# A change to a kernel

A Trainium2 kernel in Tile for eight cores. Each change is traced through the code before it is run; then its result is given, and at the end why.

## The inputs

From the reference program:

~~~python
D_MODEL = 1024
BATCH = 1
SEQ = 1024
DEPTH = 1
ATT_HEADS = 8
ATT_HEAD_DIM = 64
ATT_WIDTH = ATT_HEADS * ATT_HEAD_DIM
Q_BLOCK = 128
FORGET_BIAS_CENTER = 2.0
GM_GROUPS = 4
GM_GROUP_DIM = 128
GM_WIDTH = GM_GROUPS * GM_GROUP_DIM
GM_CHUNK = 128
PEER_HEADS = 8
PEER_KEY_DIM = 256
PEER_HALF = PEER_KEY_DIM // 2
N_KEYS = 128
N_EXPERTS = N_KEYS * N_KEYS
PEER_TOPK = 16
PEER_TOK_BLOCK = 128
IN_COLS = 3 * ATT_WIDTH + ATT_HEADS + 2 * GM_WIDTH + 2 * D_MODEL
SPLIT_POINTS = (ATT_WIDTH, 2 * ATT_WIDTH, 3 * ATT_WIDTH, 3 * ATT_WIDTH + ATT_HEADS,
                3 * ATT_WIDTH + ATT_HEADS + 2 * GM_WIDTH,
                3 * ATT_WIDTH + ATT_HEADS + 2 * GM_WIDTH + D_MODEL)
EPS = 1e-6
kernel_name = "fox_gmlp_peer_adaln_hybrid"
_drawn_inputs = setup_float32
def setup_float32(seed: int = 0) -> dict:
    key = jax.random.key(0)
    ks = jax.random.split(key, 20)
    nrm = jax.random.normal
    L, D = DEPTH, D_MODEL
    return {
        "x": nrm(ks[0], (BATCH, SEQ, D), jnp.float32),
        "c": nrm(ks[1], (BATCH, D), jnp.float32),
        "w_mod": nrm(ks[2], (L, D, 6 * D), jnp.float32) * (0.5 * D ** -0.5),
        "b_mod": nrm(ks[3], (L, 6 * D), jnp.float32) * 0.02,
        "norm1_g": 1.0 + 0.05 * nrm(ks[4], (L, D), jnp.float32),
        "w_in": nrm(ks[5], (L, D, IN_COLS), jnp.float32) * D ** -0.5,
        "b_forget": FORGET_BIAS_CENTER + 0.5 * nrm(ks[6], (L, ATT_HEADS), jnp.float32),
        "ln_v_g": 1.0 + 0.05 * nrm(ks[7], (L, GM_WIDTH), jnp.float32),
        "w_spatial": nrm(ks[8], (L, GM_GROUPS, GM_CHUNK, GM_CHUNK), jnp.float32) * GM_CHUNK ** -0.5,
        "b_spatial": 1.0 + 0.1 * nrm(ks[9], (L, GM_GROUPS, GM_CHUNK), jnp.float32),
        "w_branch_a": nrm(ks[10], (L, ATT_WIDTH, D), jnp.float32) * ATT_WIDTH ** -0.5,
        "w_branch_b": nrm(ks[11], (L, GM_WIDTH, D), jnp.float32) * GM_WIDTH ** -0.5,
        "w_out": nrm(ks[12], (L, D, D), jnp.float32) * D ** -0.5,
        "norm2_g": 1.0 + 0.05 * nrm(ks[13], (L, D), jnp.float32),
        "w_query": nrm(ks[14], (L, D, PEER_HEADS * PEER_KEY_DIM), jnp.float32) * D ** -0.5,
        "sub_keys": nrm(ks[15], (L, PEER_HEADS, 2, N_KEYS, PEER_HALF), jnp.float32) * PEER_HALF ** -0.5,
        "expert_u": nrm(ks[16], (L, N_EXPERTS, D), jnp.float32) * D ** -0.5,
        "expert_v": nrm(ks[17], (L, N_EXPERTS, D), jnp.float32) * PEER_HEADS ** -0.5,
        "final_g": 1.0 + 0.05 * nrm(ks[18], (D,), jnp.float32),
    }
def setup_float32(seed=0):
    import zlib
    import numpy as np
    out = dict(_drawn_inputs(seed))
    spreads = {}
    factors = {'b_mod': 3.358,
     'norm1_g': 4.522,
     'b_forget': 2.716,
     'ln_v_g': 8.0,
     'b_spatial': 4.318,
     'norm2_g': 14.066}
    for name, (base, spread) in spreads.items():
        noise = np.random.default_rng([zlib.crc32(name.encode()), seed]).standard_normal(out[name].shape)
        drawn = base * np.exp(spread * noise) if base else spread * noise
        out[name] = __import__('jax').numpy.asarray(drawn.astype(out[name].dtype))
    for name, factor in factors.items():
        out[name] = (out[name] * factor).astype(out[name].dtype)
    return out
def setup_inputs():
    return {k: jnp.asarray(v).astype(jnp.bfloat16) for k, v in setup_float32(0).items()}
~~~

## The kernel

This version passes the check below. Parts that the changes do not touch are left out, as marked.

~~~python
import numpy as np
import ml_dtypes
import concourse.bass as bass
from concourse import mybir
AF = mybir.ActivationFunctionType
OP = mybir.AluOpType
AX = mybir.AxisListType
F32 = mybir.dt.float32
BF16 = mybir.dt.bfloat16
I32 = mybir.dt.int32
U16 = mybir.dt.uint16
PS = bass.MemoryType.PSUM
GROUPS = [list(range(8))]
EPS = 1e-6
CORES = ("core_a", "core_b", "hbm")
TC = 16
def input_shard_spec():
    return {
        "w_mod": (None, None, CORES),
        "b_mod": (None, CORES),
        "b_forget": (None, CORES),
        "expert_u": (None, CORES, None),
        "expert_v": (None, CORES, None),
    }
def _consts():
    bf = ml_dtypes.bfloat16
    ident = np.eye(128, dtype=np.float32)
    tri = np.triu(np.ones((128, 128), np.float32))
# ... lines 29 to 34 left out
    iota = np.tile(np.arange(128, dtype=np.int32), (128, 1))
    iob = np.repeat(np.arange(128, dtype=np.float32), TC)[None, :]
    return dict(
        identb=ident.astype(bf), identf=ident, tri=tri, neg=neg.astype(bf), negt=neg.T.astype(bf),
        mask=mask, iota=iota, iob=iob.astype(bf),
    )
def kernel(tc, ins, outs):
    nc = tc.nc
    out = outs[0]
    V, A, T, G, S = nc.vector, nc.scalar, nc.tensor, nc.gpsimd, nc.sync
    KB = 1024
    pid = nc.sync.partition_id()
    cd = {k: nc.inline_tensor(np.ascontiguousarray(v), name="k_" + k) for k, v in _consts().items()}
    with (
        tc.tile_pool(name="m", bufs=1) as m,
        tc.tile_pool(name="sm", bufs=1) as sm,
        tc.tile_pool(name="psum", bufs=1, space=PS) as psum,
    ):
        def at(kb, shape, dt, name, bufs=1):
            return m.tile(shape, dt, name=name, tag=name, offset=int(kb * KB), bufs=bufs)
        def ps1(shape, dt=F32, name="ps1"):
            return psum.tile(shape, dt, name=name, tag="b1", bufs=4)
        def ps2(shape, dt=F32, name="ps2"):
            return psum.tile(shape, dt, name=name, tag="b2", bufs=2)
        identb = sm.tile([128, 128], BF16, name="identb")
        identf = sm.tile([128, 128], F32, name="identf")
        iota = sm.tile([128, 128], I32, name="iota")
        mod_cols = sm.tile([128, 48], F32, name="mod_cols")
        ng = sm.tile([128, 2, 8], BF16, name="ng")
        mhalf = sm.tile([128, 1], F32, name="mhalf")
        epst = sm.tile([128, 1], F32, name="epst")
        c_sb = sm.tile([128, 8], BF16, name="c_sb")
        bfor = sm.tile([128, 1], BF16, name="bfor")
        mask8 = sm.tile([112, 8], F32, name="mask8")
        tiles = (tc, ins, out, nc, pid, cd, at, ps1, ps2, m, sm)
        with tc.manual_schedule():
            _body(*tiles, identb, identf, iota, mod_cols, ng, mhalf, epst, c_sb, bfor, mask8)
def _body(tc, ins, out, nc, pid, cd, at, ps1, ps2, m, sm, identb, identf, iota, mod_cols, ng, mhalf, epst, c_sb, bfor,
          mask8):
    V, A, T, G, S = nc.vector, nc.scalar, nc.tensor, nc.gpsimd, nc.sync
    KB = 1024
    A.preload_act_table_set("natural_log_exp_and_others")
    S.dma_start(out=c_sb[:], in_=ins["c"][0, :].rearrange("(p k) -> p k", p=128))
    w_mod = at(90, [128, 8, 768], BF16, "w_mod")
    wmd = ins["w_mod"][0].rearrange("(p k) m -> p k m", p=128)
    S.dma_start(out=w_mod[:, 0:4], in_=wmd[:, 0:4])
    S.dma_start(out=w_mod[:, 4:8], in_=wmd[:, 4:8])
    b_mod = at(50, [1, 768], BF16, "b_mod")
    S.dma_start(out=b_mod[:], in_=ins["b_mod"][:, :])
    S.dma_start(out=identb[:], in_=cd["identb"][:, :])
    def ring(name):
        return m.tile([128, 1024], BF16, name=name, tag="ring", offset=122 * KB, bufs=8)
# ... lines 87 to 89 left out
    def xload(b):
        xt = ring("xt")
        S.dma_start(out=xt[:], in_=ins["x"][0, b * 128:(b + 1) * 128, :])
        xs.append(xt)
    def wload(c0, c1, src):
        S.dma_start(out=wall[:, :, c0:c1], in_=w_in[:, :, bass.ds(src, c1 - c0)])
# ... lines 96 to 105 left out
        A.dma_start(out=ng[:, w, :], in_=ins[nm][0, :].rearrange("(k p) -> p k", p=128))
    A.dma_start(out=bfor[:], in_=ins["b_forget"][0:1, 0:1].broadcast_to([128, 1]))
    A.dma_start(out=identf[:], in_=cd["identf"][:, :])
    tri = at(6, [128, 128], F32, "tri")
    neg = at(4, [128, 128], BF16, "neg")
    negt = at(4.25, [128, 128], BF16, "negt")
    lng = at(6.5, [128, 512], BF16, "lng")
    wsp = at(7.5, [128, 4, 128], BF16, "wsp")
    bsp = at(8.5, [128, 4, 128], BF16, "bsp")
    kn = at(10, [128, 16, 128], BF16, "kn")
    S.dma_start(out=mask8[:], in_=cd["mask"][:, :])
    S.dma_start(out=tri[:], in_=cd["tri"][:, :])
    S.dma_start(out=neg[:], in_=cd["neg"][:, :])
    S.dma_start(out=negt[:], in_=cd["negt"][:, :])
    wload(321, 449, pid * 128 + 2568)
    wload(449, 577, pid * 128 + 3592)
    S.dma_start(out=wsp[:], in_=ins["w_spatial"][0].rearrange("g t s -> t g s"))
    S.dma_start(out=lng[:], in_=ins["ln_v_g"][0:1, :].broadcast_to([128, 512]))
    S.dma_start(out=bsp[:], in_=ins["b_spatial"][0:1].broadcast_to([128, 4, 128]))
    S.dma_start(out=kn[:], in_=ins["sub_keys"][0].rearrange("h p (a j) d -> (h p a) j d", j=16))
    V.memset(mhalf[:], -0.5)
    V.memset(epst[:], EPS)
    qT = at(186.5, [112, 1024], BF16, "qT")
    kT = at(188.5, [112, 1024], BF16, "kT")
    vb = at(199.75, [128, 8, 65], BF16, "vb")
    one = sm.tile([128, 128], F32, name="one")
    lf = sm.tile([128, 9], F32, name="lf")
    cp = sm.tile([128, 88], BF16, name="cp")
    mp = sm.tile([128, 112], BF16, name="mp")
# ... lines 135 to 142 left out
    sc = sm.tile([128, 8], F32, name="sc")
    sil = sm.tile([128, 8], BF16, name="sil")
# ... lines 145 to 153 left out
    for j in range(2):
        V.tensor_tensor(mrow[:, j * 384:(j + 1) * 384], pms[j][:], b_mod[:, j * 384:(j + 1) * 384], OP.add)
    mod8 = at(56, [8, 768], F32, "mod8")
    with tc.collective(replica_groups=GROUPS, shared_outs=[mod8[:]], sems=1) as cc:
        inc = cc.remote_dma_broadcast_einops(
            mod8[:], mrow[:], remote_sem=cc.sems[0], repeat="R p f -> S (R p) f")
        cc.wait_inc(cc.sems[0], inc, acquire=[mod8[:]])
    wb = at(138, [128, 4, 1024], BF16, "wb")
    S.dma_start(out=wb[:], in_=ins["w_branch_b"][0].rearrange("(k p) m -> p k m", p=128))
    wa = at(90, [128, 4, 1024], BF16, "wa")
    S.dma_start(out=wa[:], in_=ins["w_branch_a"][0].rearrange("(k p) m -> p k m", p=128))
    x_own = at(180.5, [128, 1024], BF16, "x_own")
    S.dma_start(out=x_own[:], in_=ins["x"][0, bass.ds(pid * 128, 128), :])
    wo = at(106, [128, 8, 1024], BF16, "wo")
    S.dma_start(out=wo[:], in_=ins["w_out"][0].rearrange("(k p) m -> p k m", p=128))
    mdram = nc.dram_tensor("mod_scratch", [8, 768], F32)
    mflat = mdram[:, :].rearrange("r f -> (r f)")
    S.dma_start(out=mdram[:, :], in_=mod8[:])
    xT = at(74, [128, 8, 1024], BF16, "xT")
    ssq = sm.tile([128, 8], F32, name="ssq")
    rst = sm.tile([128, 8], F32, name="rst")
    a1 = sm.tile([128, 8], F32, name="a1")
    a2 = sm.tile([128, 8], F32, name="a2")
    shb = sm.tile([128, 8, 2], BF16, name="shb")
# ... lines 178 to 196 left out
    rhl = sm.tile([128, 8, 2], BF16, name="rhl")
    V.tensor_copy(rhl[:, :, 0], rst[:])
    V.tensor_tensor(rhl[:, :, 1], rst[:], rhl[:, :, 0], OP.subtract)
    V.scalar_tensor_tensor(a2[:], mod_cols[:, 32:40], 1.0, ng[:, 1, :], OP.add, OP.mult)
    for k in range(8):
        A.activation(wm[:, k, 193:321], wall[:, k, 193:321], AF.Copy, scale=a1[:, k:k + 1])
    for k in range(8):
        G.tensor_scalar(wm[:, k, 321:577], wall[:, k, 321:577], a1[:, k:k + 1], None, OP.mult)
    pbv = ps1([128, 65], name="pbv")
    for k in range(8):
        for w in range(2):
            T.matmul(pbv[:], shb[:, k, w:w + 1].broadcast_to([128, 128]), wall[:, k, 128:193],
                     start=k + w == 0, stop=k + w == 8)
    pbq = ps1([128, 2], name="pbq")
    for k in range(8):
        T.matmul(pbq[:], wall[:, k, 0:128], shb[:, k, :], start=k == 0, stop=k == 7)
    vbias = sm.tile([128, 65], F32, name="vbias")
    biasq = sm.tile([128, 1], F32, name="biasq")
    bias3 = sm.tile([128, 3], F32, name="bias3")
    bq8 = sm.tile([128, 1], F32, name="bq8")
    fbias = sm.tile([128, 1], F32, name="fbias")
# ... lines 218 to 231 left out
    def qkmm(h):
        pq = ps1([128, 512], name="pq")
        for k in range(8):
            T.matmul(pq[:], wm[:, k, 0:128], xT[:, k, h * 512:(h + 1) * 512], start=k == 0, stop=k == 7)
        pqs.append(pq)
    qkmm(0)
    vt = at(195, [128, 8, 65], F32, "vt")
    fl = sm.tile([128, 8], F32, name="fl")
    nab = sm.tile([128, 8], F32, name="nab")
    lex = sm.tile([128, 8], F32, name="lex")
# ... lines 242 to 255 left out
    def qk_evac(h):
        hs = slice(h * 512, (h + 1) * 512)
        qk = at(170.5, [128, 512], F32, "qk", bufs=2)
        V.tensor_tensor(qk[:], pqs[h][:], rb[:, hs], OP.mult)
        A.activation(qT[0:64, hs], qk[0:64, :], AF.Identity, scale=0.125, bias=bq8[0:64, :])
        A.activation(kT[0:64, hs], qk[64:128, :], AF.Identity, bias=biasq[64:128, :])
    zs = at(164.5, [128, 8, 128], BF16, "zs")
    zg = at(166.5, [128, 8, 2, 128], BF16, "zg")
    def zmm(n, h):
        pz = ps1([128, 512], name="pz")
        for k in range(8):
            T.matmul(pz[:], wm[:, k, 193 + n * 128:321 + n * 128], xT[:, k, h * 512:(h + 1) * 512],
                     start=k == 0, stop=k == 7)
        return pz
    zts = {}
    def zcopy(h, pz):
        zts[h] = at(66 + 2 * h, [128, 512], F32, "zt0%d" % h)
        A.copy(zts[h][:], pz[:])
    def zevac(n, h, pz):
        zt = at(70, [128, 512], F32, "zt", bufs=2)
        V.tensor_tensor(zt[:], pz[:], rb[:, h * 512:(h + 1) * 512], OP.mult)
        A.activation(zg[:, h * 4:(h + 1) * 4, n - 1, :], zt[:].rearrange("p (b t) -> p b t", b=4), AF.Identity,
                     bias=bias3[:, n:n + 1])
    r1 = sm.tile([128, 8], F32, name="r1")
    r2 = sm.tile([128, 8], F32, name="r2")
    V.tensor_copy(cp[:, 64:72], pc[:])
    V.tensor_tensor(r1[:], pc[:], cp[:, 64:72], OP.subtract)
    V.tensor_copy(cp[:, 72:80], r1[:])
    V.tensor_tensor(r2[:], r1[:], cp[:, 72:80], OP.subtract)
    V.tensor_copy(cp[:, 80:88], r2[:])
    qk_evac(0)
    pz00 = zmm(0, 0)
    pct = ps1([88, 128], BF16, name="pct")
    T.transpose(pct[:], cp[:], identb[:])
    def cumrows(hf):
        ms = slice(4 * hf, 4 * hf + 4)
        V.tensor_tensor(kT[64:88, hf * 512:(hf + 1) * 512].rearrange("p (b k) -> p b k", b=4),
                        pct[64:88, :].unsqueeze(1).broadcast_to([24, 4, 128]),
                        mask8[64:88, ms].unsqueeze(2).broadcast_to([24, 4, 128]), OP.mult)
    cumrows(0)
    pbc = ps1([128, 3, 2], name="pbc")
    for n, c0 in enumerate((193, 321, 449)):
        for k in range(8):
            T.matmul(pbc[:, n, :], wall[:, k, c0:c0 + 128], shb[:, k, :], start=k == 0, stop=k == 7)
    qk_evac(1)
    V.tensor_reduce(bias3[:], pbc[:], AX.X, OP.add)
    mxs = sm.tile([128, 8], F32, name="mxs")
    mres = sm.tile([128, 8], F32, name="mres")
    pT = at(190.5, [128, 36, 128], BF16, "pT")
    off = {}
    o = 0
    for hf in range(2):
        for j in range(4 * hf + 4):
            off[hf, j] = o
            o += hf * 4 + 4 - max(j, hf * 4)
    def smm(i):
        n = (i + 1) * 128
        sp = ps2([128, 1024], name="sp")
        for c0 in range(0, n, 512):
            c1 = min(n, c0 + 512)
            last = c1 == n
            T.matmul(sp[:, c0:c1], qT[0:88, i * 128:n], kT[0:88, c0:c1], start=True, stop=not last)
            if last:
                T.matmul(sp[:, i * 128:n], identb[:], neg[:], start=False, stop=True)
        return sp
    def smx(i, sp):
        V.tensor_reduce(mxs[:, i:i + 1], sp[:, 0:(i + 1) * 128], AX.X, OP.max, negate=True)
    def mparts(hf):
        ms = slice(4 * hf, 4 * hf + 4)
        V.tensor_copy(mp[:, 96 + 4 * hf:100 + 4 * hf], mxs[:, ms])
        V.tensor_tensor(mres[:, ms], mxs[:, ms], mp[:, 96 + 4 * hf:100 + 4 * hf], OP.subtract)
        V.tensor_copy(mp[:, 104 + 4 * hf:108 + 4 * hf], mres[:, ms])
        pmt = ps1([112, 128], BF16, name="pmt")
        T.transpose(pmt[:], mp[:], identb[:])
        return pmt
    def mrows(hf, pmt):
        V.tensor_tensor(qT[96:112, hf * 512:hf * 512 + 512].rearrange("p (b k) -> p b k", b=4),
                        pmt[96:112, :].unsqueeze(1).broadcast_to([16, 4, 128]),
                        mask8[96:112, 4 * hf:4 * hf + 4].unsqueeze(2).broadcast_to([16, 4, 128]), OP.mult)
    def pexp(hf, j):
        q0 = max(j * 128, hf * 512)
        n = hf * 512 + 512 - q0
        st_ = ps1([128, 512], name="st_")
        diag = j >= 4 * hf
        T.matmul(st_[:, 0:n], kT[:, j * 128:(j + 1) * 128], qT[:, q0:q0 + n], start=True, stop=not diag)
        if diag:
            T.matmul(st_[:, 0:128], identb[:], negt[:], start=False, stop=True)
        o = off[hf, j]
        A.activation(pT[:, o:o + n // 128, :], st_[:, 0:n].rearrange("p (b q) -> p b q", q=128), AF.Exp)
    yT = at(151, [128, 1024], BF16, "yT")
    def pvy(hf):
        py = ps1([128, 4, 128], name="py")
        for i in range(4 * hf, 4 * hf + 4):
            for j in range(i + 1):
                T.matmul(py[:, i % 4, 0:65], pT[:, off[hf, j] + i - max(j, 4 * hf), :], vb[:, j, :],
                         start=j == 0, stop=j == i)
        return py
    def yout(hf, py):
        rs = sm.tile([128, 4], F32, name="rs", tag="rs", bufs=2)
        ysc = at(153, [128, 4, 2, 64], BF16, "ysc", bufs=2)
        V.reciprocal(rs[:], py[:, :, 64])
        V.tensor_tensor(ysc[:], py[:, :, 0:64].unsqueeze(2).broadcast_to([128, 4, 2, 64]),
                        rs[:].unsqueeze(2).unsqueeze(3).broadcast_to([128, 4, 2, 64]), OP.mult)
        pyt = ps1([128, 4, 128], BF16, name="pyt")
        for i in range(4):
            T.transpose(pyt[:, i, :], ysc[:, i].rearrange("t w d -> t (w d)"), identb[:])
        return V.tensor_copy(yT[:, hf * 512:(hf + 1) * 512].rearrange("p (b q) -> p b q", b=4), pyt[:])
    zr = at(170.5, [128, 8, 128], BF16, "zr")
    zgr = at(172.5, [128, 8, 2, 128], BF16, "zgr")
    ya = at(102, [128, 8, 128], BF16, "ya")
    yp = at(104, [128, 4, 128], BF16, "yp")
    zcopy(0, pz00)
    A.preload_act_table_set("exp_and_others")
    for i in range(4):
        smx(i, smm(i))
    pz01 = zmm(0, 1)
    zcopy(1, pz01)
    cumrows(1)
    pmt = mparts(0)
    smx(4, smm(4))
    mrows(0, pmt)
    sp = smm(5)
    for j in range(4):
        pexp(0, j)
    smx(5, sp)
    smx(6, smm(6))
    smx(7, smm(7))
    pyA = pvy(0)
    pmt = mparts(1)
    mrows(1, pmt)
    for h in range(2):
        V.tensor_tensor(zts[h][:], zts[h][:], rb[:, h * 512:(h + 1) * 512], OP.mult)
    for j in range(4):
        pexp(1, j)
    pz10 = zmm(1, 0)
    for j in range(4, 8):
        pexp(1, j)
    yout(0, pyA)
    pyB = pvy(1)
    y_done = yout(1, pyB)
    for h in range(2):
        A.activation(zs[:, h * 4:(h + 1) * 4, :], zts[h][:].rearrange("p (b t) -> p b t", b=4), AF.Gelu_apprx_tanh,
                     bias=bias3[:, 0:1])
    zevac(1, 0, pz10)
    for n, h in ((1, 1), (2, 0), (2, 1)):
        pz = zmm(n, h)
        zevac(n, h, pz)
    rv = sm.tile([128, 1], F32, name="rv")
    with tc.collective(replica_groups=GROUPS, shared_outs=[zr[:], zgr[:], ya[:]], sems=3) as cc:
        inc1 = cc.remote_dma_broadcast_einops(
            ya[:], yT[:], remote_sem=cc.sems[1], rearrange="R p (S t) -> S p R t")
        inc0 = cc.remote_dma_broadcast_einops(
            zr[:], zs[:].rearrange("p r t -> p (r t)"), remote_sem=cc.sems[0], rearrange="R p (S f) -> S p R f")
        cc.wait_inc(cc.sems[0], inc0, acquire=[zr[:]])
        inc2 = cc.remote_dma_broadcast_einops(
            zgr[:].rearrange("p r n t -> p r (n t)"), zg[:].rearrange("p r n t -> p (r n t)"),
            remote_sem=cc.sems[2], rearrange="R p (S f) -> S p R f")
        cc.wait_inc(cc.sems[1], inc1, acquire=[ya[:]])
        cc.wait_inc(cc.sems[2], inc2, acquire=[zgr[:]])
    keysT = at(0, [128, 16, 128], BF16, "keysT")
    def keys_tr(l8):
        pk = ps1([128, 8, 128], BF16, name="pk")
        for n in range(8):
            T.transpose(pk[:, n, :], kn[:, l8 * 8 + n, :], identb[:])
        A.copy(keysT[:].rearrange("d l (a j) -> d j l a", j=16)[:, l8 * 8:l8 * 8 + 8],
               pk[:].rearrange("d j (l a) -> d j l a", a=8))
    g1row = at(176.5, [128, 1024], F32, "g1row")
    S.dma_start(out=g1row[:], in_=mflat[2048:3072].unsqueeze(0).broadcast_to([128, 1024]))
    V.tensor_scalar(g1row[:], g1row[:], 0.5, None, OP.mult)
    wsT = at(157.5, [128, 4, 128], BF16, "wsT")
    pw = ps1([128, 4, 128], BF16, name="pw")
    for g in range(4):
        T.transpose(pw[:, g, :], wsp[:, g, :], identb[:])
    V.tensor_tensor(wsT[:], pw[:], tri[:].unsqueeze(1).broadcast_to([128, 4, 128]), OP.mult)
    keys_tr(0)
    keys_tr(1)
    uT = at(10, [128, 8, 2048], BF16, "uT")
    uns = {}
    def uload(e):
        uns[e] = ring("un")
        return S.dma_start(out=uns[e][:], in_=ins["expert_u"][0, e * 128:(e + 1) * 128, :])
    def after(late, early):
        tc.add_manual_dep(late.ins, early.ins.name, mybir.DependencyInfo(
            mybir.DependencyClass.Sync, mybir.DependencyReason.DATA), reason="issue order of loads and exchanges")
    def utr(e, eng):
        pu = ps1([128, 8, 128], BF16, name="pu")
        for k in range(8):
            T.transpose(pu[:, k, :], uns[e][:, k * 128:(k + 1) * 128], identb[:])
        if eng is A:
            A.copy(uT[:, :, e * 128:(e + 1) * 128], pu[:])
        else:
            V.tensor_copy(uT[:, :, e * 128:(e + 1) * 128], pu[:])
    for e in range(8):
        d = uload(e)
        if e == 4:
            after(d, y_done)
    wqs = []
    wqd = ins["w_query"][0].rearrange("(k p) m -> p k m", p=128)
    for n in range(4):
        w = at(42 + 8 * n, [128, 2, 2048], BF16, "wq%d" % n)
        S.dma_start(out=w[:], in_=wqd[:, 2 * n:2 * n + 2])
        wqs.append(w)
    pvv = ps1([128, 4, 128], BF16, name="pvv")
    for g in range(4):
        T.transpose(pvv[:, g, :], zr[:, 4 + g, :], identb[:])
    for e in range(2):
        utr(e, A)
    st = sm.tile([128, 6], F32, name="st")
    mv = sm.tile([128, 2], F32, name="mv")
    vl = at(146, [128, 512], F32, "vl")
    vl2 = at(148, [128, 512], BF16, "vl2")
    V.bn_stats(st[:], pvv[:].rearrange("p g t -> p (g t)"))
    V.bn_aggr(mv[:], st[:])
    V.tensor_scalar(rv[:], mv[:, 1:2], EPS, None, OP.add)
    G.tensor_tensor(rv[:], rv[:], mhalf[:], OP.pow)
    V.tensor_scalar(vl[:], pvv[:].rearrange("p g t -> p (g t)"), mv[:, 0:1], rv[:], OP.subtract, OP.mult)
    V.tensor_tensor(vl2[:], vl[:], lng[:], OP.mult)
    gt = at(160.5, [128, 8, 2, 128], F32, "gt")
    for n in range(2):
        A.activation(gt[:, :, n, :], zgr[:, :, n, :], AF.Tanh, scale=0.5)
    pmx = ps1([128, 4, 128], name="pmx")
    for g in range(4):
        T.matmul(pmx[:, g, :], vl2[:, g * 128:(g + 1) * 128], wsT[:, g, :], start=True, stop=True)
    ybf = at(158.5, [128, 4, 128], F32, "ybf")
    ybT = at(149, [128, 4, 128], BF16, "ybT")
    V.tensor_tensor(ybf[:], pmx[:], bsp[:], OP.add)
    V.tensor_tensor(ybT[:], ybf[:], zr[:, 0:4, :], OP.mult)
    ma = at(186.5, [128, 8, 128], F32, "ma")
    mb = at(182.5, [128, 8, 128], F32, "mb")
    mgT = at(190.5, [128, 8, 128], BF16, "mgT")
    for w in range(2):
        V.tensor_copy(yp[64 * w:64 * w + 64], ya[64 * w:64 * w + 64].rearrange("p (n w) t -> p n w t", w=2)[:, :, w, :])
    pa = ps2([128, 8, 128], name="pa")
    for n in range(8):
        for k in range(4):
            T.matmul(pa[:, n, :], wa[:, k, n * 128:(n + 1) * 128], yp[:, k, :], start=k == 0, stop=k == 3)
    pb = ps2([128, 8, 128], name="pb")
    for n in range(8):
        for k in range(4):
            T.matmul(pb[:, n, :], wb[:, k, n * 128:(n + 1) * 128], ybT[:, k, :], start=k == 0, stop=k == 3)
    V.scalar_tensor_tensor(ma[:], gt[:, :, 0, :], 1.0, pa[:], OP.add, OP.mult)
    for n in range(0, 8, 4):
        V.scalar_tensor_tensor(mb[:, n:n + 4], gt[:, n:n + 4, 1, :], 1.0, pb[:, n:n + 4], OP.add, OP.mult)
        V.tensor_tensor(mgT[:, n:n + 4], ma[:, n:n + 4], mb[:, n:n + 4], OP.add)
    for e in range(2, 4):
        utr(e, A)
    for e in range(8, 12):
        uload(e)
    h2T = at(4, [128, 8, 128], BF16, "h2T")
    x1 = at(6, [128, 1024], F32, "x1")
    ss2 = sm.tile([128, 2], F32, name="ss2")
    rs2 = sm.tile([128, 1], F32, name="rs2")
    t1 = at(192.5, [128, 1024], F32, "t1")
    for h in range(2):
        hs = slice(h * 512, (h + 1) * 512)
        po = ps1([128, 512], name="po")
        for k in range(8):
            T.matmul(po[:], mgT[:, k, :], wo[:, k, hs], start=k == 0, stop=k == 7)
        V.tensor_tensor(t1[:, hs], po[:], g1row[:, hs], OP.mult)
        V.tensor_tensor(x1[:, hs], t1[:, hs], x_own[:, hs], OP.add)
        jk = at(164.5, [128, 512], BF16, "jk")
        A.activation(jk[:], x1[:, hs], AF.Square, accum_out=ss2[:, h:h + 1])
    for e in range(4, 10):
        utr(e, A)
        if e < 8:
            uload(e + 8)
    S.dma_start(out=iota[:], in_=cd["iota"][:, :])
    iob = at(186.5, [128, 128, TC], BF16, "iob")
    S.dma_start(out=iob[:].rearrange("p i t -> p (i t)"), in_=cd["iob"][0:1, :].broadcast_to([128, 128 * TC]))
    V.tensor_tensor(rs2[:], ss2[:, 0:1], ss2[:, 1:2], OP.add)
    V.tensor_scalar(rs2[:], rs2[:], 1.0 / 1024, EPS, OP.mult, OP.add)
    G.tensor_tensor(rs2[:], rs2[:], mhalf[:], OP.pow)
    xn2 = at(197, [128, 1024], BF16, "xn2")
    V.tensor_scalar(xn2[:], x1[:], rs2[:], None, OP.mult)
# ... lines 530 to 538 left out
    with tc.collective(replica_groups=GROUPS, shared_outs=[h2all[:]], sems=1) as cc:
        inc = cc.remote_dma_broadcast_einops(
            h2all[:].rearrange("p r k t -> p r (k t)"), h2T[:].rearrange("p k t -> p (k t)"),
            remote_sem=cc.sems[0], repeat="R p f -> S p R f")
        cc.wait_inc(cc.sems[0], inc, acquire=[h2all[:]])
    act = at(90, [128, 16, 8, 128], BF16, "act")
    units = [(e, th) for th in range(2) for e in range(16)]
    def unit(n):
        for e, th in units[:n]:
            pe = ps1([128, 4, 128], name="pe")
            for k in range(8):
                T.matmul(pe[:], uT[:, k, e * 128:(e + 1) * 128], h2all[:, th * 4:(th + 1) * 4, k, :],
                         start=k == 0, stop=k == 7)
            A.activation(act[:, e, th * 4:(th + 1) * 4, :], pe[:], AF.Gelu_apprx_tanh)
        del units[:n]
    top = at(190.5, [128, 16, 16], F32, "top")
    qhl = {}
    def query(l4):
        pq2 = ps1([128, 4, 128], name="pq2")
        for n in range(4):
            l = l4 * 4 + n
            for k in range(8):
                T.matmul(pq2[:, n, :], wqs[k // 2][:, k % 2, l * 128:(l + 1) * 128], h2T[:, k, :], start=k == 0, stop=k == 7)
        qh = at(162.5, [128, 4, 128], BF16, "qh", bufs=4)
        ql = at(166.5, [128, 4, 128], BF16, "ql", bufs=4)
        A.copy(qh[:], pq2[:])
        V.tensor_tensor(ql[:], pq2[:], qh[:], OP.subtract)
        qhl[l4] = qh, ql
    def score(l8):
        sk = at(170.5, [128, 8, 128], F32, "sk", bufs=2)
        psc = ps2([128, 8, 128], name="psc")
        for n in range(8):
            qh, ql = qhl[(l8 * 8 + n) // 4]
            T.matmul(psc[:, n, :], qh[:, n % 4, :], keysT[:, l8 * 8 + n, :], start=True, stop=False)
            T.matmul(psc[:, n, :], ql[:, n % 4, :], keysT[:, l8 * 8 + n, :], start=False, stop=True)
        V.scalar_tensor_tensor(sk[:].bitcast(I32), psc[:].bitcast(I32), -128,
                               iota[:].unsqueeze(1).broadcast_to([128, 8, 128]), OP.bitwise_and, OP.bitwise_or)
        return sk
    def topk(l8, sk):
        ls = range(8)
        for n in ls:
            V.max(top[:, l8 * 8 + n, 0:8], sk[:, n, :])
        for n in ls:
            V.match_replace(sk[:, n, :], top[:, l8 * 8 + n, 0:8], sk[:, n, :], -3e38)
        for n in ls:
            V.max(top[:, l8 * 8 + n, 8:16], sk[:, n, :])
# ... lines 585 to 587 left out
    s1 = score(1)
    topk(0, s0)
    topk(1, s1)
    for e in range(10, 16):
        utr(e, A)
    unit(8)
    top4 = top[:].rearrange("t (h p) a -> t h p a", p=2)
    it = at(191.5, [128, 16, 16], I32, "it")
    it4 = it[:].rearrange("t (h p) a -> t h p a", p=2)
# ... lines 597 to 613 left out
    m1 = sm.tile([128, 8, 8], F32, name="m1")
    m2 = sm.tile([128, 8, 8], F32, name="m2")
# ... lines 616 to 628 left out
    zz = sm.tile([128, 8], F32, name="zz")
# ... lines 630 to 665 left out
    for ch in range(2):
# ... lines 667 to 679 left out
        with tc.collective(replica_groups=GROUPS, shared_outs=[grecv[:, ch]], sems=1) as cc:
            inc = cc.remote_dma_broadcast_einops(
                grecv[:, ch].rearrange("p r i t -> p r (i t)"),
                gsend[:, ch].rearrange("p i t -> p (i t)"),
                remote_sem=cc.sems[0], rearrange="R p (S f) -> S p R f")
            cc.wait_inc(cc.sems[0], inc, acquire=[grecv[:, ch]])
    for r in range(8):
        if r == 4:
# ... lines 688 to 693 left out
        S.dma_start(out=vv1[:, n * 4:n * 4 + 4], in_=vsrc[:, n * 4:n * 4 + 4, 512:1024])
    g2row = at(170.5, [128, 1024], F32, "g2row")
    fgrow = at(174.5, [128, 1024], BF16, "fgrow")
    t2s = at(178.5, [128, 1024], F32, "t2s")
    yo = at(182.5, [128, 1024], BF16, "yo")
    sqj = at(184.5, [128, 512], BF16, "sqj")
    S.dma_start(out=g2row[:], in_=mflat[5120:6144].unsqueeze(0).broadcast_to([128, 1024]))
    S.dma_start(out=fgrow[:], in_=ins["final_g"][:].unsqueeze(0).broadcast_to([128, 1024]))
    ss3 = sm.tile([128, 3], F32, name="ss3")
    rs3 = sm.tile([128, 1], F32, name="rs3")
    chunks = ((0, 512, 26, 186.5), (512, 384, 34, 194.5), (896, 128, 40, 42))
    recvs = [at(kb, [128, 8, dn], BF16, "recv%d" % c) for c, (d0, dn, _, kb) in enumerate(chunks)]
    with tc.collective(replica_groups=GROUPS, shared_outs=[q[:] for q in recvs], sems=3) as cc:
        for c, (d0, dn, pkb, _) in enumerate(chunks):
            vvd, v0 = (vv0, d0) if d0 < 512 else (vv1, d0 - 512)
            part = at(pkb, [128, 8, dn], BF16, "part%d" % c)
            for r in range(8):
                po2 = ps1([128, dn], name="po2")
                for e in range(16):
                    T.matmul(po2[:], act[:, e, r, :], vvd[:, e, v0:v0 + dn], start=e == 0, stop=e == 15)
                A.copy(part[:, r, :], po2[:])
            inc = cc.remote_dma_broadcast_einops(
                recvs[c][:], part[:].rearrange("p s d -> p (s d)"), remote_sem=cc.sems[c],
                rearrange="R p (S d) -> S p R d")
            cc.wait_inc(cc.sems[c], inc, acquire=[recvs[c][:]])
            cs = slice(d0, d0 + dn)
            red = at(176.5, [128, dn], F32, "red%d" % c)
            V.tensor_reduce(red[:], recvs[c][:].rearrange("p r d -> p d r"), AX.X, OP.add)
            V.tensor_tensor(t2s[:, cs], red[:], g2row[:, cs], OP.mult)
            V.tensor_tensor(x1[:, cs], x1[:, cs], t2s[:, cs], OP.add)
            A.activation(sqj[:, 0:dn], x1[:, cs], AF.Square, accum_out=ss3[:, c:c + 1])
            V.tensor_tensor(t2s[:, cs], x1[:, cs], fgrow[:, cs], OP.mult)
    V.tensor_reduce(rs3[:], ss3[:], AX.X, OP.add)
    V.tensor_scalar(rs3[:], rs3[:], 1.0 / 1024, EPS, OP.mult, OP.add)
    G.tensor_tensor(rs3[:], rs3[:], mhalf[:], OP.pow)
    yas = [at(74 + 4 * n, [128, 8, 256], BF16, "yall%d" % n) for n in range(4)]
    V.tensor_scalar(yo[:, 0:256], t2s[:, 0:256], rs3[:], None, OP.mult)
    A.activation(yo[:, 256:512], t2s[:, 256:512], AF.Copy, scale=rs3[:])
    V.tensor_scalar(yo[:, 512:1024], t2s[:, 512:1024], rs3[:], None, OP.mult)
    with tc.collective(replica_groups=GROUPS, shared_outs=[y[:] for y in yas], sems=4) as cc:
# ... lines 734 to 736 left out
        for n in range(4):
            cc.wait_inc(cc.sems[n], incs[n], acquire=[yas[n][:]])
    for n in range(4):
        S.dma_start(out=out[0].rearrange("(r p) d -> p r d", p=128)[:, :, n * 256:(n + 1) * 256], in_=yas[n][:])
~~~

## The check

Each version is built for the chip and then run in the instruction-level simulator with its race detector on. The run must end, and the outputs must be finite and agree with the reference within bounds. A version can fail by a data race, a semaphore race, a deadlock, NaN or inf, wrong values, a read of memory that it has not written, or a refusal by the build. The simulator fills memory that was never written with NaN and refuses most reads of bytes that still belong to an earlier tile. Tile gives a tile its slot at its first write; tiles of one tag take their slots in the order in which the code first writes them, while other ready work may be reordered; a deadlock over slots is found when the kernel is built.

## Change 1, to the kernel above

~~~diff
--- before.py
+++ after.py
@@ -158,17 +158,6 @@
         inc = cc.remote_dma_broadcast_einops(
             mod8[:], mrow[:], remote_sem=cc.sems[0], repeat="R p f -> S (R p) f")
         cc.wait_inc(cc.sems[0], inc, acquire=[mod8[:]])
-    wb = at(138, [128, 4, 1024], BF16, "wb")
-    S.dma_start(out=wb[:], in_=ins["w_branch_b"][0].rearrange("(k p) m -> p k m", p=128))
-    wa = at(90, [128, 4, 1024], BF16, "wa")
-    S.dma_start(out=wa[:], in_=ins["w_branch_a"][0].rearrange("(k p) m -> p k m", p=128))
-    x_own = at(180.5, [128, 1024], BF16, "x_own")
-    S.dma_start(out=x_own[:], in_=ins["x"][0, bass.ds(pid * 128, 128), :])
-    wo = at(106, [128, 8, 1024], BF16, "wo")
-    S.dma_start(out=wo[:], in_=ins["w_out"][0].rearrange("(k p) m -> p k m", p=128))
-    mdram = nc.dram_tensor("mod_scratch", [8, 768], F32)
-    mflat = mdram[:, :].rearrange("r f -> (r f)")
-    S.dma_start(out=mdram[:, :], in_=mod8[:])
     xT = at(74, [128, 8, 1024], BF16, "xT")
     ssq = sm.tile([128, 8], F32, name="ssq")
     rst = sm.tile([128, 8], F32, name="rst")
@@ -202,6 +191,46 @@
         A.activation(wm[:, k, 193:321], wall[:, k, 193:321], AF.Copy, scale=a1[:, k:k + 1])
     for k in range(8):
         G.tensor_scalar(wm[:, k, 321:577], wall[:, k, 321:577], a1[:, k:k + 1], None, OP.mult)
+    keysT = at(0, [128, 16, 128], BF16, "keysT")
+    def keys_tr(l8):
+        pk = ps1([128, 8, 128], BF16, name="pk")
+        for n in range(8):
+            T.transpose(pk[:, n, :], kn[:, l8 * 8 + n, :], identb[:])
+        A.copy(keysT[:].rearrange("d l (a j) -> d j l a", j=16)[:, l8 * 8:l8 * 8 + 8],
+               pk[:].rearrange("d j (l a) -> d j l a", a=8))
+    uT = at(10, [128, 8, 2048], BF16, "uT")
+    uns = {}
+    def uload(e):
+        uns[e] = ring("un")
+        return S.dma_start(out=uns[e][:], in_=ins["expert_u"][0, e * 128:(e + 1) * 128, :])
+    def after(late, early):
+        tc.add_manual_dep(late.ins, early.ins.name, mybir.DependencyInfo(
+            mybir.DependencyClass.Sync, mybir.DependencyReason.DATA), reason="issue order of loads and exchanges")
+    def utr(e, eng, big=False):
+        pu = (ps2 if big else ps1)([128, 8, 128], BF16, name="pu")
+        for k in range(8):
+            T.transpose(pu[:, k, :], uns[e][:, k * 128:(k + 1) * 128], identb[:])
+        if eng is A:
+            A.copy(uT[:, :, e * 128:(e + 1) * 128], pu[:])
+        elif eng is V:
+            V.tensor_copy(uT[:, :, e * 128:(e + 1) * 128], pu[:])
+        else:
+            return pu
+    for e in range(8):
+        uload(e)
+    wb = at(138, [128, 4, 1024], BF16, "wb")
+    S.dma_start(out=wb[:], in_=ins["w_branch_b"][0].rearrange("(k p) m -> p k m", p=128))
+    wa = at(90, [128, 4, 1024], BF16, "wa")
+    S.dma_start(out=wa[:], in_=ins["w_branch_a"][0].rearrange("(k p) m -> p k m", p=128))
+    x_own = at(180.5, [128, 1024], BF16, "x_own")
+    S.dma_start(out=x_own[:], in_=ins["x"][0, bass.ds(pid * 128, 128), :])
+    wo = at(106, [128, 8, 1024], BF16, "wo")
+    S.dma_start(out=wo[:], in_=ins["w_out"][0].rearrange("(k p) m -> p k m", p=128))
+    mdram = nc.dram_tensor("mod_scratch", [8, 768], F32)
+    mflat = mdram[:, :].rearrange("r f -> (r f)")
+    S.dma_start(out=mdram[:, :], in_=mod8[:])
+    g1row = at(176.5, [128, 1024], F32, "g1row")
+    S.dma_start(out=g1row[:], in_=mflat[2048:3072].unsqueeze(0).broadcast_to([128, 1024]))
     pbv = ps1([128, 65], name="pbv")
     for k in range(8):
         for w in range(2):
@@ -260,7 +289,7 @@
         A.activation(qT[0:64, hs], qk[0:64, :], AF.Identity, scale=0.125, bias=bq8[0:64, :])
         A.activation(kT[0:64, hs], qk[64:128, :], AF.Identity, bias=biasq[64:128, :])
     zs = at(164.5, [128, 8, 128], BF16, "zs")
-    zg = at(166.5, [128, 8, 2, 128], BF16, "zg")
+    zgs = [at(166.5 + 2 * n, [128, 8, 128], BF16, "zg%d" % n) for n in range(2)]
     def zmm(n, h):
         pz = ps1([128, 512], name="pz")
         for k in range(8):
@@ -274,7 +303,7 @@
     def zevac(n, h, pz):
         zt = at(70, [128, 512], F32, "zt", bufs=2)
         V.tensor_tensor(zt[:], pz[:], rb[:, h * 512:(h + 1) * 512], OP.mult)
-        A.activation(zg[:, h * 4:(h + 1) * 4, n - 1, :], zt[:].rearrange("p (b t) -> p b t", b=4), AF.Identity,
+        return A.activation(zgs[n - 1][:, h * 4:(h + 1) * 4, :], zt[:].rearrange("p (b t) -> p b t", b=4), AF.Identity,
                      bias=bias3[:, n:n + 1])
     r1 = sm.tile([128, 8], F32, name="r1")
     r2 = sm.tile([128, 8], F32, name="r2")
@@ -284,7 +313,6 @@
     V.tensor_tensor(r2[:], r1[:], cp[:, 72:80], OP.subtract)
     V.tensor_copy(cp[:, 80:88], r2[:])
     qk_evac(0)
-    pz00 = zmm(0, 0)
     pct = ps1([88, 128], BF16, name="pct")
     T.transpose(pct[:], cp[:], identb[:])
     def cumrows(hf):
@@ -293,11 +321,13 @@
                         pct[64:88, :].unsqueeze(1).broadcast_to([24, 4, 128]),
                         mask8[64:88, ms].unsqueeze(2).broadcast_to([24, 4, 128]), OP.mult)
     cumrows(0)
+    pz00 = zmm(0, 0)
     pbc = ps1([128, 3, 2], name="pbc")
     for n, c0 in enumerate((193, 321, 449)):
         for k in range(8):
             T.matmul(pbc[:, n, :], wall[:, k, c0:c0 + 128], shb[:, k, :], start=k == 0, stop=k == 7)
     qk_evac(1)
+    cumrows(1)
     V.tensor_reduce(bias3[:], pbc[:], AX.X, OP.add)
     mxs = sm.tile([128, 8], F32, name="mxs")
     mres = sm.tile([128, 8], F32, name="mres")
@@ -361,118 +391,100 @@
             T.transpose(pyt[:, i, :], ysc[:, i].rearrange("t w d -> t (w d)"), identb[:])
         return V.tensor_copy(yT[:, hf * 512:(hf + 1) * 512].rearrange("p (b q) -> p b q", b=4), pyt[:])
     zr = at(170.5, [128, 8, 128], BF16, "zr")
-    zgr = at(172.5, [128, 8, 2, 128], BF16, "zgr")
+    zgr = [at(172.5 + 2 * n, [128, 8, 128], BF16, "zgr%d" % n) for n in range(2)]
     ya = at(102, [128, 8, 128], BF16, "ya")
     yp = at(104, [128, 4, 128], BF16, "yp")
     zcopy(0, pz00)
     A.preload_act_table_set("exp_and_others")
     for i in range(4):
         smx(i, smm(i))
+    sp4, sp5 = smm(4), smm(5)
+    pmt = mparts(0)
+    smx(4, sp4)
+    mrows(0, pmt)
+    smx(5, sp5)
+    smx(6, smm(6))
+    for j in range(4):
+        pexp(0, j)
+    smx(7, smm(7))
     pz01 = zmm(0, 1)
     zcopy(1, pz01)
-    cumrows(1)
-    pmt = mparts(0)
-    smx(4, smm(4))
-    mrows(0, pmt)
-    sp = smm(5)
-    for j in range(4):
-        pexp(0, j)
-    smx(5, sp)
-    smx(6, smm(6))
-    smx(7, smm(7))
     pyA = pvy(0)
+    pus = [utr(0, None, True), utr(1, None, True)]
     pmt = mparts(1)
     mrows(1, pmt)
+    for j in range(4):
+        pexp(1, j)
+    for e in range(2):
+        V.tensor_copy(uT[:, :, e * 128:(e + 1) * 128], pus[e][:])
+    utr(2, V, True)
     for h in range(2):
         V.tensor_tensor(zts[h][:], zts[h][:], rb[:, h * 512:(h + 1) * 512], OP.mult)
-    for j in range(4):
-        pexp(1, j)
-    pz10 = zmm(1, 0)
     for j in range(4, 8):
         pexp(1, j)
+    utr(3, V, True)
     yout(0, pyA)
     pyB = pvy(1)
     y_done = yout(1, pyB)
     for h in range(2):
         A.activation(zs[:, h * 4:(h + 1) * 4, :], zts[h][:].rearrange("p (b t) -> p b t", b=4), AF.Gelu_apprx_tanh,
                      bias=bias3[:, 0:1])
-    zevac(1, 0, pz10)
-    for n, h in ((1, 1), (2, 0), (2, 1)):
-        pz = zmm(n, h)
-        zevac(n, h, pz)
-    rv = sm.tile([128, 1], F32, name="rv")
-    with tc.collective(replica_groups=GROUPS, shared_outs=[zr[:], zgr[:], ya[:]], sems=3) as cc:
-        inc1 = cc.remote_dma_broadcast_einops(
-            ya[:], yT[:], remote_sem=cc.sems[1], rearrange="R p (S t) -> S p R t")
-        inc0 = cc.remote_dma_broadcast_einops(
-            zr[:], zs[:].rearrange("p r t -> p (r t)"), remote_sem=cc.sems[0], rearrange="R p (S f) -> S p R f")
-        cc.wait_inc(cc.sems[0], inc0, acquire=[zr[:]])
-        inc2 = cc.remote_dma_broadcast_einops(
-            zgr[:].rearrange("p r n t -> p r (n t)"), zg[:].rearrange("p r n t -> p (r n t)"),
-            remote_sem=cc.sems[2], rearrange="R p (S f) -> S p R f")
-        cc.wait_inc(cc.sems[1], inc1, acquire=[ya[:]])
-        cc.wait_inc(cc.sems[2], inc2, acquire=[zgr[:]])
-    keysT = at(0, [128, 16, 128], BF16, "keysT")
-    def keys_tr(l8):
-        pk = ps1([128, 8, 128], BF16, name="pk")
-        for n in range(8):
-            T.transpose(pk[:, n, :], kn[:, l8 * 8 + n, :], identb[:])
-        A.copy(keysT[:].rearrange("d l (a j) -> d j l a", j=16)[:, l8 * 8:l8 * 8 + 8],
-               pk[:].rearrange("d j (l a) -> d j l a", a=8))
-    g1row = at(176.5, [128, 1024], F32, "g1row")
-    S.dma_start(out=g1row[:], in_=mflat[2048:3072].unsqueeze(0).broadcast_to([128, 1024]))
     V.tensor_scalar(g1row[:], g1row[:], 0.5, None, OP.mult)
-    wsT = at(157.5, [128, 4, 128], BF16, "wsT")
-    pw = ps1([128, 4, 128], BF16, name="pw")
-    for g in range(4):
-        T.transpose(pw[:, g, :], wsp[:, g, :], identb[:])
-    V.tensor_tensor(wsT[:], pw[:], tri[:].unsqueeze(1).broadcast_to([128, 4, 128]), OP.mult)
-    keys_tr(0)
-    keys_tr(1)
-    uT = at(10, [128, 8, 2048], BF16, "uT")
-    uns = {}
-    def uload(e):
-        uns[e] = ring("un")
-        return S.dma_start(out=uns[e][:], in_=ins["expert_u"][0, e * 128:(e + 1) * 128, :])
-    def after(late, early):
-        tc.add_manual_dep(late.ins, early.ins.name, mybir.DependencyInfo(
-            mybir.DependencyClass.Sync, mybir.DependencyReason.DATA), reason="issue order of loads and exchanges")
-    def utr(e, eng):
-        pu = ps1([128, 8, 128], BF16, name="pu")
-        for k in range(8):
-            T.transpose(pu[:, k, :], uns[e][:, k * 128:(k + 1) * 128], identb[:])
-        if eng is A:
-            A.copy(uT[:, :, e * 128:(e + 1) * 128], pu[:])
-        else:
-            V.tensor_copy(uT[:, :, e * 128:(e + 1) * 128], pu[:])
-    for e in range(8):
+    for e in range(8, 12):
         d = uload(e)
-        if e == 4:
+        if e == 8:
             after(d, y_done)
     wqs = []
     wqd = ins["w_query"][0].rearrange("(k p) m -> p k m", p=128)
-    for n in range(4):
+    def wqload(n):
         w = at(42 + 8 * n, [128, 2, 2048], BF16, "wq%d" % n)
-        S.dma_start(out=w[:], in_=wqd[:, 2 * n:2 * n + 2])
         wqs.append(w)
-    pvv = ps1([128, 4, 128], BF16, name="pvv")
-    for g in range(4):
-        T.transpose(pvv[:, g, :], zr[:, 4 + g, :], identb[:])
-    for e in range(2):
-        utr(e, A)
+        return S.dma_start(out=w[:], in_=wqd[:, 2 * n:2 * n + 2])
+    wqload(0)
+    rv = sm.tile([128, 1], F32, name="rv")
     st = sm.tile([128, 6], F32, name="st")
     mv = sm.tile([128, 2], F32, name="mv")
     vl = at(146, [128, 512], F32, "vl")
     vl2 = at(148, [128, 512], BF16, "vl2")
-    V.bn_stats(st[:], pvv[:].rearrange("p g t -> p (g t)"))
-    V.bn_aggr(mv[:], st[:])
-    V.tensor_scalar(rv[:], mv[:, 1:2], EPS, None, OP.add)
-    G.tensor_tensor(rv[:], rv[:], mhalf[:], OP.pow)
-    V.tensor_scalar(vl[:], pvv[:].rearrange("p g t -> p (g t)"), mv[:, 0:1], rv[:], OP.subtract, OP.mult)
-    V.tensor_tensor(vl2[:], vl[:], lng[:], OP.mult)
-    gt = at(160.5, [128, 8, 2, 128], F32, "gt")
+    wsT = at(157.5, [128, 4, 128], BF16, "wsT")
+    a2a = "R p (S f) -> S p R f"
+    with tc.collective(replica_groups=GROUPS, shared_outs=[zr[:], ya[:], zgr[0][:], zgr[1][:]], sems=4) as cc:
+        inc1 = cc.remote_dma_broadcast_einops(ya[:], yT[:], remote_sem=cc.sems[1], rearrange=a2a)
+        inc0 = cc.remote_dma_broadcast_einops(
+            zr[:], zs[:].rearrange("p r t -> p (r t)"), remote_sem=cc.sems[0], rearrange=a2a)
+        cc.wait_inc(cc.sems[0], inc0, acquire=[zr[:]])
+        zevac(1, 0, zmm(1, 0))
+        pw = ps1([128, 4, 128], BF16, name="pw")
+        for g in range(4):
+            T.transpose(pw[:, g, :], wsp[:, g, :], identb[:])
+        V.tensor_tensor(wsT[:], pw[:], tri[:].unsqueeze(1).broadcast_to([128, 4, 128]), OP.mult)
+        zevac(1, 1, zmm(1, 1))
+        inc2 = cc.remote_dma_broadcast_einops(
+            zgr[0][:], zgs[0][:].rearrange("p r t -> p (r t)"), remote_sem=cc.sems[2], rearrange=a2a)
+        pvv = ps1([128, 4, 128], BF16, name="pvv")
+        for g in range(4):
+            T.transpose(pvv[:, g, :], zr[:, 4 + g, :], identb[:])
+        V.bn_stats(st[:], pvv[:].rearrange("p g t -> p (g t)"))
+        V.bn_aggr(mv[:], st[:])
+        V.tensor_scalar(rv[:], mv[:, 1:2], EPS, None, OP.add)
+        G.tensor_tensor(rv[:], rv[:], mhalf[:], OP.pow)
+        zevac(2, 0, zmm(2, 0))
+        V.tensor_scalar(vl[:], pvv[:].rearrange("p g t -> p (g t)"), mv[:, 0:1], rv[:], OP.subtract, OP.mult)
+        V.tensor_tensor(vl2[:], vl[:], lng[:], OP.mult)
+        g_done = zevac(2, 1, zmm(2, 1))
+        cc.wait_inc(cc.sems[1], inc1, acquire=[ya[:]])
+        inc3 = cc.remote_dma_broadcast_einops(
+            zgr[1][:], zgs[1][:].rearrange("p r t -> p (r t)"), remote_sem=cc.sems[3], rearrange=a2a)
+        cc.wait_inc(cc.sems[2], inc2, acquire=[zgr[0][:]])
+        cc.wait_inc(cc.sems[3], inc3, acquire=[zgr[1][:]])
+    after(wqload(1), g_done)
+    wqload(2)
+    wqload(3)
+    for w in range(2):
+        V.tensor_copy(yp[64 * w:64 * w + 64], ya[64 * w:64 * w + 64].rearrange("p (n w) t -> p n w t", w=2)[:, :, w, :])
+    gts = [at(160.5 + 4 * n, [128, 8, 128], F32, "gt%d" % n) for n in range(2)]
     for n in range(2):
-        A.activation(gt[:, :, n, :], zgr[:, :, n, :], AF.Tanh, scale=0.5)
+        A.activation(gts[n][:], zgr[n][:], AF.Tanh, scale=0.5)
     pmx = ps1([128, 4, 128], name="pmx")
     for g in range(4):
         T.matmul(pmx[:, g, :], vl2[:, g * 128:(g + 1) * 128], wsT[:, g, :], start=True, stop=True)
@@ -483,8 +495,6 @@
     ma = at(186.5, [128, 8, 128], F32, "ma")
     mb = at(182.5, [128, 8, 128], F32, "mb")
     mgT = at(190.5, [128, 8, 128], BF16, "mgT")
-    for w in range(2):
-        V.tensor_copy(yp[64 * w:64 * w + 64], ya[64 * w:64 * w + 64].rearrange("p (n w) t -> p n w t", w=2)[:, :, w, :])
     pa = ps2([128, 8, 128], name="pa")
     for n in range(8):
         for k in range(4):
@@ -493,14 +503,11 @@
     for n in range(8):
         for k in range(4):
             T.matmul(pb[:, n, :], wb[:, k, n * 128:(n + 1) * 128], ybT[:, k, :], start=k == 0, stop=k == 3)
-    V.scalar_tensor_tensor(ma[:], gt[:, :, 0, :], 1.0, pa[:], OP.add, OP.mult)
+    V.scalar_tensor_tensor(ma[:], gts[0][:], 1.0, pa[:], OP.add, OP.mult)
     for n in range(0, 8, 4):
-        V.scalar_tensor_tensor(mb[:, n:n + 4], gt[:, n:n + 4, 1, :], 1.0, pb[:, n:n + 4], OP.add, OP.mult)
+        V.scalar_tensor_tensor(mb[:, n:n + 4], gts[1][:, n:n + 4, :], 1.0, pb[:, n:n + 4], OP.add, OP.mult)
         V.tensor_tensor(mgT[:, n:n + 4], ma[:, n:n + 4], mb[:, n:n + 4], OP.add)
-    for e in range(2, 4):
-        utr(e, A)
-    for e in range(8, 12):
-        uload(e)
+    utr(4, A)
     h2T = at(4, [128, 8, 128], BF16, "h2T")
     x1 = at(6, [128, 1024], F32, "x1")
     ss2 = sm.tile([128, 2], F32, name="ss2")
@@ -515,10 +522,12 @@
         V.tensor_tensor(x1[:, hs], t1[:, hs], x_own[:, hs], OP.add)
         jk = at(164.5, [128, 512], BF16, "jk")
         A.activation(jk[:], x1[:, hs], AF.Square, accum_out=ss2[:, h:h + 1])
-    for e in range(4, 10):
-        utr(e, A)
-        if e < 8:
-            uload(e + 8)
+    keys_tr(0)
+    keys_tr(1)
+    utr(5, A)
+    utr(6, A, True)
+    for e in range(12, 15):
+        uload(e)
     S.dma_start(out=iota[:], in_=cd["iota"][:, :])
     iob = at(186.5, [128, 128, TC], BF16, "iob")
     S.dma_start(out=iob[:].rearrange("p i t -> p (i t)"), in_=cd["iob"][0:1, :].broadcast_to([128, 128 * TC]))
@@ -588,9 +597,11 @@
     s1 = score(1)
     topk(0, s0)
     topk(1, s1)
-    for e in range(10, 16):
-        utr(e, A)
-    unit(8)
+    utr(7, A)
+    uload(15)
+    for n in range(8):
+        utr(8 + n, A)
+        unit(1)
     top4 = top[:].rearrange("t (h p) a -> t h p a", p=2)
     it = at(191.5, [128, 16, 16], I32, "it")
     it4 = it[:].rearrange("t (h p) a -> t h p a", p=2)
@@ -703,6 +714,15 @@
     rs3 = sm.tile([128, 1], F32, name="rs3")
     chunks = ((0, 512, 26, 186.5), (512, 384, 34, 194.5), (896, 128, 40, 42))
     recvs = [at(kb, [128, 8, dn], BF16, "recv%d" % c) for c, (d0, dn, _, kb) in enumerate(chunks)]
+    reds = [at(kb, [128, dn], F32, "red%d" % c) for c, (dn, kb) in enumerate(((512, 176.5), (384, 44), (128, 46)))]
+    def resid(c):
+        d0, dn = chunks[c][:2]
+        cs = slice(d0, d0 + dn)
+        V.tensor_reduce(reds[c][:], recvs[c][:].rearrange("p r d -> p d r"), AX.X, OP.add)
+        V.tensor_tensor(t2s[:, cs], reds[c][:], g2row[:, cs], OP.mult)
+        V.tensor_tensor(x1[:, cs], x1[:, cs], t2s[:, cs], OP.add)
+        A.activation(sqj[:, 0:dn], x1[:, cs], AF.Square, accum_out=ss3[:, c:c + 1])
+        V.tensor_tensor(t2s[:, cs], x1[:, cs], fgrow[:, cs], OP.mult)
     with tc.collective(replica_groups=GROUPS, shared_outs=[q[:] for q in recvs], sems=3) as cc:
         for c, (d0, dn, pkb, _) in enumerate(chunks):
             vvd, v0 = (vv0, d0) if d0 < 512 else (vv1, d0 - 512)
@@ -716,13 +736,9 @@
                 recvs[c][:], part[:].rearrange("p s d -> p (s d)"), remote_sem=cc.sems[c],
                 rearrange="R p (S d) -> S p R d")
             cc.wait_inc(cc.sems[c], inc, acquire=[recvs[c][:]])
-            cs = slice(d0, d0 + dn)
-            red = at(176.5, [128, dn], F32, "red%d" % c)
-            V.tensor_reduce(red[:], recvs[c][:].rearrange("p r d -> p d r"), AX.X, OP.add)
-            V.tensor_tensor(t2s[:, cs], red[:], g2row[:, cs], OP.mult)
-            V.tensor_tensor(x1[:, cs], x1[:, cs], t2s[:, cs], OP.add)
-            A.activation(sqj[:, 0:dn], x1[:, cs], AF.Square, accum_out=ss3[:, c:c + 1])
-            V.tensor_tensor(t2s[:, cs], x1[:, cs], fgrow[:, cs], OP.mult)
+            if c:
+                resid(c - 1)
+        resid(2)
     V.tensor_reduce(rs3[:], ss3[:], AX.X, OP.add)
     V.tensor_scalar(rs3[:], rs3[:], 1.0 / 1024, EPS, OP.mult, OP.add)
     G.tensor_tensor(rs3[:], rs3[:], mhalf[:], OP.pow)
~~~

### Trace

1. The diff, hunk by hunk.
 - The loads of `wb`, `wa`, `x_own` and `wo` and the store into `mdram` move below the `wm` scaling; the load of `g1row` moves up to there. `keysT`, `keys_tr`, `uT`, `uload`, `after` and `utr` are defined there, and eight `uload` calls are issued there (tag "ring").
 - `zg` becomes `zgs[0..1]` at 166.5 and 168.5; `zevac` returns its instruction.
 - `pz00` moves below `cumrows(0)`, and `cumrows(1)` moves up below `qk_evac(1)`.
 - `zgr` becomes two tiles at 172.5 and 174.5. The score and softmax part is reordered with `sp4, sp5` (tag b2). `utr(0..3)` enter it with `big=True` (b2). The collective gains a fourth semaphore and encloses the `zmm`, `pw` and `pvv` work.
 - `gt` is split into `gts`; the `yp` copy moves up; `utr(4)` stays behind `mgT`.
 - `keys_tr(0)` and `keys_tr(1)` move behind `x1`; `utr(5)`, `utr(6)` and the loads of 12..14 follow.
 - `utr(7..15)` and `unit(1)` alternate.
 - `red` becomes `reds` at 176.5, 44 and 46; `resid` runs one chunk late.

2. Ring loads. The tag has 8 buffers of 1024 x 2 B = 2 KiB, at 122 to 138 KiB. The first eight `un` tiles follow the `xt` tiles, whose readers include left-out lines before this point. Load 8 takes the slot of load 0, which `utr(0)` reads; 9, 10 and 11 need `utr(1..3)`. Those transposes are written before `for e in range(8, 12)`. Loads 12..14 need `utr(4..6)`, which precede them, and load 15 needs `utr(7)`, which precedes it too. The ring order itself is consistent.

3. PSUM tag b1 (4 buffers) around the moved `pz00`. Tiles there are `pq` for both halves (the second call is in left-out lines or between them), `pc`, `pct`, `pz00` and `pbc`. The Vector engine reads `pc` and then, in `qk_evac(0)`, the first `pq` before `pct` is written, so the live set is pq(1), `pct`, `pz00`, `pbc`: four. `qk_evac(1)` and `cumrows(1)` release two on the Vector engine, and `bias3` releases `pbc`. `zcopy(0, pz00)` follows on the Scalar engine. No slot cycle appears in these lines.

4. PSUM tag b2 (2 buffers, 4 KiB each). `smm(0..3)` are each reduced by `smx` at once. `sp4` and `sp5` fill both buffers, and `mparts(0)` needs only b1. `smx(4, sp4)` and `smx(5, sp5)` come before `smm(6)`. Then `pus` takes two b2 buffers after `smx(6)` and `smx(7)`. A bf16 [128, 8, 128] tile is 2 KiB and fits. `utr(2, V, True)` needs the buffer of `pus[0]`, so the Vector copy of `pus[0]` into `uT` must complete first. That copy stands before `utr(2)`, so the order is right provided the copy can start.

5. Can that copy start? It is `V.tensor_copy(uT[:, :, e * 128:(e + 1) * 128], pus[e][:])`, and for e = 0 it is the first write of `uT`, the point at which `uT` gets its place. `uT = at(10, [128, 8, 2048], BF16, "uT")` covers 8 x 2048 x 2 = 32768 B per partition, bytes 10240 to 43008. Its plane k starts at 10240 + 4096k, and the slice e = 0 of plane 0 is bytes 10240 to 10496.
 The neighbour is `kn = at(10, [128, 16, 128], BF16, "kn")`: 16 x 128 x 2 = 4096 B, bytes 10240 to 14336. `kn[:, 0, :]` is bytes 10240 to 10496, exactly the bytes of the first `uT` slice. The whole of `kn` coincides with plane 0 of `uT`.

6. Is `kn` finished by then? Its printed readers are in `keys_tr`: `T.transpose(pk[:, n, :], kn[:, l8 * 8 + n, :], identb[:])`. Before the change, `keys_tr(0)` and `keys_tr(1)` stood above the first `utr`, so `kn` was dead when `uT` was first written. After the change only the definition moved up; the two calls stand below the `x1` loop, behind `utr(0)` through `utr(4)`. `kn` is loaded once, near the start, and nothing reloads it or copies it under another name in the printed lines. So rows l = 0..15 are all still needed when `uT` wants the bytes.

7. Following the dependency. `uT` must wait for the release of `kn`; that release depends on all accessors of `kn`, its load and the sixteen transposes of the two `keys_tr` calls on the Tensor engine. Under `tc.manual_schedule()` the written order is kept per engine, and the Trainium skill's PSUM page states that Vector queues are strict FIFO and matmuls start in program order.
 - Vector: copy of `pus[0]` waits for the release of `kn`. Behind it stand the copy for `utr(2)`, `yout`, `zevac`, `mgT` and `x1`.
 - Tensor: `utr(2)` needs a b2 buffer, held by `pus[0]` and `pus[1]` until the waiting Vector copies are done. `keys_tr(0)` stands after `utr(2)`, after `pa` and `pb` and after the `po` matmuls, which need `mgT` from the Vector engine.
 Hence the copy waits on `keys_tr`, and `keys_tr` waits on the copy by two independent chains. No iteration or core escapes it; it occurs at e = 0.

8. Could reordering of other ready work free it? Running `keys_tr` early would require the scheduler to lift it over the Tensor instructions written before it; the manual schedule gives the written order. If the builder instead let the write through, `keys_tr(0)` would read bytes belonging to `uT`, a fault of another kind but still a failure. The stated rule for placement and release gives a slot cycle found at build.

9. Remaining places, briefly.
 - `wm` is still read by `zmm(2, 1)` after `uT`'s first write, and `wall`, `wm` and `rb` have offsets in left-out lines; overlap with 10 to 42 KiB cannot be settled there.
 - `zgs` spans 166.5 to 170.5 and `zgr` 172.5 to 176.5, the same total ranges as before.
 - `gts` spans 160.5 to 168.5, over `zs` and `zgs[0]`, whose sends each precede their own wait in the collective.
 - The collective: four semaphores, each with one broadcast and one `wait_inc`; `pvv` reads `zr` after the wait on `sems[0]`, and `yp` reads `ya` after `sems[1]`. Each index matches its increment.
 - `reds`: 44 to 45.5 KiB and 46 to 46.5 KiB, above `recv2` at 42 to 44 KiB. They do not overlap each other. `resid(2)` runs after the last wait.
 - `a2a` on `yT[:]` splits 1024 into 8 x 128, the same as the former pattern.

10. Weighing. The semaphores of the collective and, apart from the `uT` copies, the softmax reordering close in the printed lines. The certain fault is `uT` first written over live `kn`, with the late `keys_tr` both needed for and blocked by that write. It is met at the first `utr` copy on every schedule in written order, and since slots are resolved during the build, a deadlock is the forecast. A read of another tile's bytes is the lesser alternative.

Verdict before the run: it deadlocks (chance of passing: 4 in 100).

### Result

The version deadlocked.

~~~text
concourse.bass_interp.DeadlockException: Deadlock detected!
Tile uT_363 (needed by I-729, InstTensorCopy from kernel.py::419) is waiting for a slot of tag 'uT' (without tag= or offset=, a tile's tag is its name) of pool 'm' (bufs=1); live tiles on the bytes of that tag's free slots: kn_157.
Tile pu_731 (needed by I-732, InstMatmult from kernel.py::212) is waiting for a slot of tag 'b2' of pool 'psum' (bufs=2); all of that tag's slots are held by pu_693, pu_702.
If the tiles on a line above must be live at the same time, raise bufs= for their tag or give some of them another tag.
If tiles on the same bytes must be live at the same time, give one of them other bytes, for example with offset= or a larger ring window.
Core 0, ins I-730, InstTensorCopy from kernel.py::419 deadlocked waiting for instruction I-729, InstTensorCopy from kernel.py::419 to start in instruction I-730
Core 0, ins I-733, InstMatmult from kernel.py::212 deadlocked waiting for instruction I-732, InstMatmult from kernel.py::212 to start in instruction I-733
Core 0, ins I-734, InstMatmult from kernel.py::212 deadlocked waiting for instruction I-732, InstMatmult from kernel.py::212 to start in instruction I-734
Core 0, ins I-736, InstMatmult from kernel.py::212 deadlocked waiting for instruction I-732, InstMatmult from kernels/tile
~~~

## Why change 1 failed

Another version passed the same check. Against the failing version (the hunks that bear on the fault; one other is left out):

~~~diff
--- before.py
+++ after.py
@@ -112,7 +112,6 @@
     lng = at(6.5, [128, 512], BF16, "lng")
     wsp = at(7.5, [128, 4, 128], BF16, "wsp")
     bsp = at(8.5, [128, 4, 128], BF16, "bsp")
-    kn = at(10, [128, 16, 128], BF16, "kn")
     S.dma_start(out=mask8[:], in_=cd["mask"][:, :])
     S.dma_start(out=tri[:], in_=cd["tri"][:, :])
     S.dma_start(out=neg[:], in_=cd["neg"][:, :])
@@ -122,7 +121,6 @@
     S.dma_start(out=wsp[:], in_=ins["w_spatial"][0].rearrange("g t s -> t g s"))
     S.dma_start(out=lng[:], in_=ins["ln_v_g"][0:1, :].broadcast_to([128, 512]))
     S.dma_start(out=bsp[:], in_=ins["b_spatial"][0:1].broadcast_to([128, 4, 128]))
-    S.dma_start(out=kn[:], in_=ins["sub_keys"][0].rearrange("h p (a j) d -> (h p a) j d", j=16))
     V.memset(mhalf[:], -0.5)
     V.memset(epst[:], EPS)
     qT = at(186.5, [112, 1024], BF16, "qT")
@@ -216,6 +214,8 @@
             V.tensor_copy(uT[:, :, e * 128:(e + 1) * 128], pu[:])
         else:
             return pu
+    kn = at(98, [128, 16, 128], BF16, "kn")
+    S.dma_start(out=kn[:], in_=ins["sub_keys"][0].rearrange("h p (a j) d -> (h p a) j d", j=16))
     for e in range(8):
         uload(e)
     wb = at(138, [128, 4, 1024], BF16, "wb")
~~~

The message says `uT_363`, needed by I-729, cannot get its slot because `kn_157` is live on the same bytes. `kn = at(10, [128, 16, 128], BF16, "kn")` takes 16 x 128 x 2 = 4096 B, bytes 10240 to 14336. `uT = at(10, [128, 8, 2048], BF16, "uT")` takes 32768 B from byte 10240, so `kn` lies wholly inside it.

The change puts the first write of `uT`, the Vector copy of `pus[0]`, in the softmax part and moves `keys_tr(0)` and `keys_tr(1)`, the last readers of `kn`, down below the `x1` loop. The copy waits for `kn`. The two `pu` tiles that it and the copy behind it should free (`pu_693`, `pu_702`) hold both b2 slots, so `pu_731` of `utr(2, V, True)` cannot start and holds the Tensor queue. `keys_tr` stands behind it there, and also behind the `po` matmuls, which need `mgT` from the Vector engine. The cycle closes.

In the kernel before the change the same two tiles share those bytes, but both `keys_tr` calls precede the first `utr`.

The rule comes from the check: a tile gets its slot at its first write; the message shows it enforced on shared bytes. The repair drops `kn` and its load at 10 and remakes it at 98 KiB, bytes 98 to 102 KiB, between `wa` (90 to 98) and `ya` (102). `uT` then waits for nothing of `kn`: a cure for this cycle.

On a chip. The build stops while the instructions are being ordered, so no program exists and nothing reaches a chip.

The trace in hindsight. The forecast was right. Steps 5 to 7 decided it: the byte overlap, the late readers, and the two b2 buffers held by `pus`. The message names exactly that pair and those holders.

Two of step 1's entries are false. The first: "`utr(4)` stays behind `mgT`". Before the change `utr(4)` ran in `for e in range(4, 10)` after the `x1` loop; behind `mgT` stood `utr(2)` and `utr(3)`. The change moves it up. The second: "`utr(7..15)` and `unit(1)` alternate". `utr(7, A)` and `uload(15)` stand before the loop, and only `utr(8)` to `utr(15)` alternate with `unit(1)`. Neither has an effect on the finding.

Step 7's written order under `tc.manual_schedule()` was an assumption about the builder; I-730 waiting for I-729 and I-733 for I-732 agree with it. The deadlock itself, with `kn_157` still live, settles step 8's doubt. Step 3 on the second `qkmm` and step 9 on `wm`, `wall` and `rb` rest on left-out lines. No second fault was named.

To carry over. When a change moves the first write of a tile earlier, list every tile sharing its bytes and check that their last readers are not queued behind that write or behind buffers it must free.
